# Rework of the HGRN readout normalisation: per-token mean square, standard deviation and scaling across TensorE, ScalarE and VectorE, with its semaphores and PE slot schedule

A Trainium2 kernel in raw Bass, reviewed for correctness before it was run.

## The reference

~~~python
import jax, jax.numpy as jnp
from jax import lax
import numpy as np
D_MODEL = 1024
BATCH = 1
SEQ = 1024
DEPTH = 2
CTX_LEN = 256
GRID_W = 64
HGRN_HEADS = 8
HGRN_HEAD_DIM = D_MODEL // HGRN_HEADS
CHUNK = 64
CONV_WIDTH = 3
FFN_HIDDEN = ((8 * D_MODEL + 3 * 256 - 1) // (3 * 256)) * 256
N_HGRN_LAYERS = (DEPTH + 1) // 2
N_CONV_LAYERS = DEPTH // 2
N_MOD = 6
EPS = 1e-6
F_FLOOR = 1e-6
kernel_name = "hybrid_hgrn2_shortconv_dit_trunk"
def _rmsnorm(x, w):
    xf = x.astype(jnp.float32)
    y = xf * lax.rsqrt(jnp.mean(xf * xf, axis=-1, keepdims=True) + EPS)
    return (y * w.astype(jnp.float32)).astype(x.dtype)
def _modulate(h, shift, scale):
    return h * (1 + scale) + shift
def _heads(t):
    return t.reshape(t.shape[:-1] + (HGRN_HEADS, HGRN_HEAD_DIM))
def _chunk_scan(q, k, v, log_f, s0):
    b, l, h, _ = q.shape
    dv = v.shape[-1]
    n = l // CHUNK
    def to_chunks(t):
        return t.astype(jnp.float32).reshape(b, n, CHUNK, h, t.shape[-1]).transpose(1, 0, 3, 2, 4)
    mask = jnp.tril(jnp.ones((CHUNK, CHUNK), dtype=bool))[:, :, None]
    def step(s, inp):
        qc, kc, vc, gc = inp
        cum = jnp.cumsum(gc, axis=2)
        o_inter = jnp.einsum("bhtk,bhkv->bhtv", qc * jnp.exp(cum), s)
        diff = cum[:, :, :, None, :] - cum[:, :, None, :, :]
        decay = jnp.where(mask, jnp.exp(jnp.where(mask, diff, 0.0)), 0.0)
        scores = jnp.einsum("bhtk,bhsk,bhtsk->bhts", qc, kc, decay)
        o = o_inter + jnp.einsum("bhts,bhsv->bhtv", scores, vc)
        last = cum[:, :, -1:, :]
        s_new = jnp.exp(last[:, :, 0, :])[..., None] * s + jnp.einsum(
            "bhsk,bhsv->bhkv", kc * jnp.exp(last - cum), vc)
        return s_new, o
    s_fin, o = lax.scan(step, s0, (to_chunks(q), to_chunks(k), to_chunks(v), to_chunks(log_f)))
    return o.transpose(1, 0, 3, 2, 4).reshape(b, l, h, dv), s_fin
def _forget_gates(z, lb):
    zf = z.astype(jnp.float32)
    f = lb + (1.0 - lb) * jax.nn.sigmoid(zf)
    log_f = jnp.log(jnp.maximum(f, F_FLOOR))
    k = (1.0 - lb) * jax.nn.sigmoid(-zf)
    return _heads(k), _heads(log_f)
def _direction(qc, vc, zc, ql, vl, zl, lb, s0):
    kc, lc = _forget_gates(zc, lb)
    kl, ll = _forget_gates(zl, lb)
    oc, s_ctx = _chunk_scan(qc, kc, vc, lc, s0)
    ol, _ = _chunk_scan(ql, kl, vl, ll, s_ctx)
    return oc, ol
def _readout(o, g, g_norm, w_out, dtype):
    o = o * lax.rsqrt(jnp.mean(o * o, axis=-1, keepdims=True) + EPS) * g_norm.astype(jnp.float32)
    o = o * jax.nn.silu(_heads(g.astype(jnp.float32)))
    return o.reshape(o.shape[:-2] + (HGRN_HEADS * HGRN_HEAD_DIM,)).astype(dtype) @ w_out
def _hgrn2_mixer(h, hc, w_in, w_out, g_norm, lb, need_ctx_out):
    lb = lb.astype(jnp.float32)
    q_scale = HGRN_HEAD_DIM ** -0.5
    ql, vl, zfl, zbl, gl = jnp.split(h @ w_in, 5, axis=-1)
    qc, vc, zfc, zbc, gc = jnp.split(hc @ w_in, 5, axis=-1)
    ql, qc = _heads(ql) * q_scale, _heads(qc) * q_scale
    vl, vc = _heads(vl), _heads(vc)
    s0 = jnp.zeros((h.shape[0], HGRN_HEADS, HGRN_HEAD_DIM, HGRN_HEAD_DIM), jnp.float32)
    def flip(t):
        return jnp.flip(t, axis=1)
    oc_f, ol_f = _direction(qc, vc, zfc, ql, vl, zfl, lb, s0)
    oc_b, ol_b = _direction(flip(qc), flip(vc), flip(zbc), flip(ql), flip(vl), flip(zbl), lb, s0)
    y = _readout(ol_f + flip(ol_b), gl, g_norm, w_out, h.dtype)
    yc = _readout(oc_f + flip(oc_b), gc, g_norm, w_out, hc.dtype) if need_ctx_out else None
    return y, yc
def _dwconv(u, w):
    pad = CONV_WIDTH // 2
    length = u.shape[1]
    up = jnp.pad(u, ((0, 0), (pad, CONV_WIDTH - 1 - pad), (0, 0)))
    out = up[:, 0:length] * w[0]
    for j in range(1, CONV_WIDTH):
        out = out + up[:, j:j + length] * w[j]
    return out
def _short_conv_mixer(h, w_in, w_conv, w_out, rows):
    b, l, d = h.shape
    gate_b, gate_c, xin = jnp.split(h @ w_in, 3, axis=-1)
    u = gate_c * xin
    if rows is None:
        y = _dwconv(u, w_conv)
    else:
        y = _dwconv(u.reshape(b * rows, GRID_W, d), w_conv).reshape(b, l, d)
    return (gate_b * y) @ w_out
def _swiglu(h, w_in, w_out):
    gate, up = jnp.split(h @ w_in, 2, axis=-1)
    return (jax.nn.silu(gate) * up) @ w_out
def setup_inputs(seed: int = 0) -> dict:
    key = jax.random.key(seed)
    ks = jax.random.split(key, 16)
    d = D_MODEL
    def nrm(k, shape, scale):
        return scale * jax.random.normal(k, shape, jnp.float32)
    return {
        "x": nrm(ks[0], (BATCH, SEQ, d), 1.0),
        "c": nrm(ks[1], (BATCH, d), 1.0),
        "ctx": nrm(ks[2], (BATCH, CTX_LEN, d), 1.0),
        "c_ctx": nrm(ks[3], (d,), 1.0),
        "ada_w": nrm(ks[4], (DEPTH, d, N_MOD * d), 0.5 * d ** -0.5),
        "ada_b": nrm(ks[5], (DEPTH, N_MOD * d), 0.01),
        "norm_w": 1.0 + nrm(ks[6], (DEPTH, 4, d), 0.05),
        "hgrn_w_in": nrm(ks[7], (N_HGRN_LAYERS, d, 5 * d), d ** -0.5),
        "hgrn_w_out": nrm(ks[8], (N_HGRN_LAYERS, d, d), d ** -0.5),
        "hgrn_gnorm": 1.0 + nrm(ks[9], (N_HGRN_LAYERS, HGRN_HEAD_DIM), 0.05),
        "hgrn_lb": 1.0 + nrm(ks[10], (N_HGRN_LAYERS, HGRN_HEADS * HGRN_HEAD_DIM), 0.5),
        "conv_w_in": nrm(ks[11], (N_CONV_LAYERS, d, 3 * d), d ** -0.5),
        "conv_w": nrm(ks[12], (N_CONV_LAYERS, CONV_WIDTH, d), CONV_WIDTH ** -0.5),
        "conv_w_out": nrm(ks[13], (N_CONV_LAYERS, d, d), d ** -0.5),
        "ffn_w_in": nrm(ks[14], (DEPTH, d, 2 * FFN_HIDDEN), d ** -0.5),
        "ffn_w_out": nrm(ks[15], (DEPTH, FFN_HIDDEN, d), FFN_HIDDEN ** -0.5),
    }
def reference(x, c, ctx, c_ctx, ada_w, ada_b, norm_w, hgrn_w_in, hgrn_w_out, hgrn_gnorm, hgrn_lb,
              conv_w_in, conv_w, conv_w_out, ffn_w_in, ffn_w_out):
    rows = x.shape[1] // GRID_W
    soft = jax.nn.softmax(hgrn_lb.astype(jnp.float32), axis=0)
    lower_bounds = jnp.cumsum(soft, axis=0) - soft[0]
    silu_c = jax.nn.silu(c)
    silu_cc = jax.nn.silu(c_ctx)
    for l in range(DEPTH):
        j = l // 2
        is_hgrn = l % 2 == 0
        need_ctx_out = l < DEPTH - 1
        mod = silu_c @ ada_w[l] + ada_b[l]
        sh1, sc1, g1, sh2, sc2, g2 = [m[:, None, :] for m in jnp.split(mod, N_MOD, axis=-1)]
        h = _modulate(_rmsnorm(x, norm_w[l, 0]), sh1, sc1)
        if is_hgrn or need_ctx_out:
            cmod = silu_cc @ ada_w[l] + ada_b[l]
            csh1, csc1, cg1, csh2, csc2, cg2 = jnp.split(cmod, N_MOD, axis=-1)
            hc = _modulate(_rmsnorm(ctx, norm_w[l, 0]), csh1, csc1)
        if is_hgrn:
            y, yc = _hgrn2_mixer(h, hc, hgrn_w_in[j], hgrn_w_out[j], hgrn_gnorm[j],
                                 lower_bounds[j], need_ctx_out)
        else:
            y = _short_conv_mixer(h, conv_w_in[j], conv_w[j], conv_w_out[j], rows)
            yc = _short_conv_mixer(hc, conv_w_in[j], conv_w[j], conv_w_out[j], None) if need_ctx_out else None
        x = x + g1 * _rmsnorm(y, norm_w[l, 1])
        hf = _modulate(_rmsnorm(x, norm_w[l, 2]), sh2, sc2)
        x = x + g2 * _rmsnorm(_swiglu(hf, ffn_w_in[l], ffn_w_out[l]), norm_w[l, 3])
        if need_ctx_out:
            ctx = ctx + cg1 * _rmsnorm(yc, norm_w[l, 1])
            hfc = _modulate(_rmsnorm(ctx, norm_w[l, 2]), csh2, csc2)
            ctx = ctx + cg2 * _rmsnorm(_swiglu(hfc, ffn_w_in[l], ffn_w_out[l]), norm_w[l, 3])
    return x
_drawn_inputs = setup_inputs
def setup_inputs(seed=0):
    import zlib
    import numpy as np
    out = dict(_drawn_inputs(seed))
    spreads = {}
    factors = {'ctx': 37.297, 'c_ctx': 26.881, 'hgrn_gnorm': 8.731}
    for name, (base, spread) in spreads.items():
        noise = np.random.default_rng([zlib.crc32(name.encode()), seed]).standard_normal(out[name].shape)
        drawn = base * np.exp(spread * noise) if base else spread * noise
        out[name] = __import__('jax').numpy.asarray(drawn.astype(out[name].dtype))
    for name, factor in factors.items():
        out[name] = (out[name] * factor).astype(out[name].dtype)
    return out
~~~

## The kernel before

This version passed the check below.

Parts that the change does not touch are left out, as marked.

~~~python
from contextlib import ExitStack
import concourse.bass as bass
from concourse import mybir
F32 = mybir.dt.float32
F32R = mybir.dt.float32r
U8 = mybir.dt.uint8
ACT = mybir.ActivationFunctionType
ALU = mybir.AluOpType
P = 128
D = 1024
KB = D // P
SEQ, CTX = 1024, 256
HALF = 512
QUARTER = 256
GRID_W = 64
HEADS = D // P
FFN = 2816
FFN_GROUPS = FFN // (2 * P)
LAT = SEQ // P
CCH = CTX // P
CHUNKS = CCH + LAT
ALL = CHUNKS * P
LEVELS = 7
EPS = 1e-6
F_FLOOR = 1e-6
FWD, BWD = 0, 1
HEAD_PARTS = (2, 3, 0, 1, 4)
HEAD_PANELS = len(HEAD_PARTS)
ADA_START = 16
ADA_GROUP = 4
G_FFN = HEADS
G_CONV = G_FFN + 4
FFN_HIDDEN_PANELS, FFN_OUT_PANELS = 4, 2
HEAD_ADA = ((), (0, 1), (), (2, 3), ())
CONV_ADA = ((0, 1), (2,), (3,))
N_HEADS = 0
N_HGRN_OUT = N_HEADS + HEADS * HEAD_PANELS
N_CONV = N_HGRN_OUT + KB
N_CONV_OUT = N_CONV + KB * 3
N_PANELS = N_CONV_OUT + KB
PAIRS = 2 * FFN_GROUPS
PRODUCTS = 7
M2, M4, M3, M5, M1, M7, M6 = range(PRODUCTS)
SUMMED = (M2, M5, M1, M7, M6)
GROUP_UNITS = 2 * PRODUCTS + 4
RAW_SLOTS = ((1, 2), (0, 1))
FFN_UNITS = GROUP_UNITS * FFN_GROUPS
FFN_PRODUCTS = PRODUCTS * PAIRS
FFN_RAWS = 6 * FFN_GROUPS
PAIR_COPIES, PAIR_ADDS = 4, 8
FIRST_ORDER = ((0, M2), (0, M4), (1, M2), (1, M4), (0, M3), (0, M5), (0, M1), (0, M7), (0, M6),
               (1, M3), (1, M5), (1, M1), (1, M7), (1, M6))
FIRST_COPIES = ((0, M2, 0), (0, M2, 1), (0, M4, 0), (1, M2, 0), (1, M2, 1), (1, M4, 0), (0, M3, 0), (1, M3, 0))
FIRST_ADDS = ((0, 1), (1, 1), (0, 2), (0, 3), (0, 4), (0, 5), (0, 6), (0, 7), (0, 8),
              (1, 2), (1, 3), (1, 4), (1, 5), (1, 6), (1, 7), (1, 8))
COPIES = ((M2, 0), (M2, 1), (M4, 0), (M3, 0))
X_SUMS = ((M4, 0, 0), (M4, 0, 1), (M4, 1, 0), (M4, 1, 1), (M3, 2, 0), (M3, 2, 1), (M1, 2, 0), (M1, 2, 1),
          (M3, 3, 0), (M3, 3, 1), (M1, 3, 0), (M1, 3, 1), (M7, 2, 0), (M7, 2, 1), (M7, 3, 0), (M7, 3, 1))
X_PARTS = ((M2, 0, 0), (M4, 0, 0), (M2, 0, 1), (M4, 0, 1), (M2, 1, 0), (M4, 1, 0), (M2, 1, 1), (M4, 1, 1),
# ... lines 60 to 63 left out
O_HEADS = 0
O_CONV = O_HEADS + 2 * HEADS * HEAD_PANELS
O_END = O_CONV + 6 * KB
SCAN_BANKS = (4, 5)
U_V, U_DIAG, U_LEVEL, U_KF, U_KVF, U_KB, U_KVB, U_O, U_BC = 0, 3, 5, 19, 22, 25, 28, 31, 33
SCAN_USES = 35
ACT_EVACS = 9
SCORE_EVACS = 14
LAST = LEVELS - 1
STATE_OPS = 9
SCAN_STEPS = 1 + 5 * LEVELS
STATE_AT = (4, 8, 9)
PARTIALS = 16 * (FFN_GROUPS - 1)
CTX_Q = 4
TURNS = ([(q, f) for f in range(4) for q in (0, 1)] + [(CTX_Q, f) for f in range(4)]
# ... lines 79 to 81 left out
NORMED = ((0, 1, 2, 3, 8, 9, 4, 5, 6, 7), tuple(range(LAT)))
# ... lines 83 to 129 left out
def scan_readers(use):
    if use < U_DIAG:
        return [("scan_evac", ACT_EVACS, use)]
    if use < U_LEVEL + 2 * LAST:
        return [("scores_evac", SCORE_EVACS, use - U_DIAG)]
    if use < U_KF:
        return [("last_scores", 4, 2 * (use - U_LEVEL - 2 * LAST) + 1)]
    if use < U_KVF:
        return [("scan_evac", ACT_EVACS, 3 + use - U_KF)]
    if use < U_KB:
        return [("state_f", STATE_OPS, STATE_AT[use - U_KVF] - 1)]
    if use < U_KVB:
        return [("scan_evac", ACT_EVACS, 6 + use - U_KB)]
    if use < U_O:
        return [("state_b", STATE_OPS, STATE_AT[use - U_KVB] - 1)]
    if use < U_BC:
        return [("o_gated", 2, use - U_O)]
    return [("mix_ready", 2, use - U_BC)]
def early(half, m):
    return (KB - 1) * half + m if m < KB - 1 else 2 * (KB - 1) + half
def pick(t, i):
    return t[i] if isinstance(i, int) else t[bass.ds(i, 1)].rearrange("o p n -> (o p) n")
def state_chunks(d):
    if d == FWD:
        return list(range(CHUNKS - 1))
    return list(range(CCH - 1, -1, -1)) + list(range(CHUNKS - 1, CCH, -1))
def build_trunk(nc, x, ctx, cond, ada, ada_bias, norm_w, lb_raw, gnorm, conv_w,
                w_hgrn_in, w_hgrn_out, w_conv_in, w_conv_out, w_ffn_in, w_ffn_out, out):
    base = (nc.sbuf_base + 31) // 32 * 32
    kept = nc.dram_tensor("kept", (LAT, P, D), F32, kind="Internal").ap()
# ... lines 160 to 242 left out
    small_at = [215.5]
    def small(name, n):
        t = at(name, small_at[0], [P, n])
        small_at[0] += (4 * n + 31) // 32 * 32 / 1024
# ... lines 247 to 254 left out
    nw = small("nw", 8 * KB)
    lbr = small("lbr", KB)
    lb_exp = small("lb_exp", 3 * KB)
    lb = small("lb", KB)
    one_minus_lb = small("one_minus_lb", KB)
    q_scale = small("q_scale", KB)
    head_scale = small("head_scale", 1)
    gn = small("gn", 1)
    cw = small("cw", 3 * KB)
    in_scale = small("in_scale", 5 * KB)
    out_scale = small("out_scale", 4 * KB)
    eps = small("eps", 1)
    y_squares, y_std, y_rstd = small("y_squares", LAT), small("y_std", LAT), small("y_rstd", LAT)
    x_squares, x_std, x_rstd = (small("x_squares", LAT + CCH), small("x_std", LAT + CCH),
                                small("x_rstd", LAT + CCH))
    ovar = small("ovar", 2 * LAT)
    orstd = small("orstd", LAT)
    ada_acc = at("ada_acc", small_at[0], [P, HALF])
    ada_half = at("ada_half0", small_at[0] + 2, [P, HALF]), at("ada_half1", 212, [P, HALF])
    out_row = small("out_row", D)
    diag_start = at("diag_start", 211, [P, 6, P])
    diag = at("diag", 212, [P, 4, P])
    assert base + (small_at[0]) * 1024 <= nc.sbuf_usable_end
    ctx_mgr = ExitStack()
    with ctx_mgr:
        psum = ctx_mgr.enter_context(nc.psum_tensor("psum", [P, 8 * HALF], F32))
        names = """panel_loaded0 panel_loaded1 w_hi_done panel_split panel_started
            gemm_full gemm_evac ctx_full ctx_evac
            ada_first0 ada_first1 ada_first2 ada_first3 start_step ada_loaded0 ada_loaded1 ada_step ada_first_done ada_summed ada_evac
            cond_zeroed ada_row_full ada_row_evac
            small_loaded x_loaded0 x_loaded1 x_loaded2 x_loaded3 ctx_loaded stored
            masks_f32 consts silu_done cmod_done params
            y_squared y_std_done y_rstd_done x_squared x_std_done x_rstd_done diag_done
            turned modulated modulated_v h_hi_done h_ready
            proj_full proj_evac y_scaled x_updated row_full row_ready
            sigmoids gates_done diag_ready scan_f scan_b k_merged scan_full scan_evac scores_evac last_scores state_f state_b
            gate_sig head_scaled gs_ready o_squared o_gated o_sum_full ovar_done orstd_ready mix_ready mods_ready
            mix_hi mix_split
            hidden_done hidden_hi_done hidden_ready partial_full partial_evac
            conv_done conv_hi conv_lo ada_half0 ada_half1 kept0 kept1 kept2 kept3
            raw_loaded0 raw_loaded1 raw_loaded2 unit_summed unit_hi unit_ready unit_started
            product_full c_copied c_added gate_ready
            x_summed x_hi x_ready x6_summed x6_hi x6_ready""".split()
        S = {n: ctx_mgr.enter_context(nc.semaphore(n)) for n in names}
        scan_sem = [S["scan_f"], S["scan_b"]]
        state_sem = [S["state_f"], S["state_b"]]
        credit = {n: c for n, c in (("scan_evac", ACT_EVACS), ("scores_evac", SCORE_EVACS), ("last_scores", 4),
                                    ("state_f", STATE_OPS), ("state_b", STATE_OPS), ("o_squared", 2),
                                    ("o_gated", 2), ("mix_ready", 2))}
        def bank(i, a=0, b=HALF):
            return psum[:, i * HALF + a:i * HALF + b]
        ada_row_out = [bank(0), bank(1)]
        ada_first_out = bank(3, 0, 2 * ADA_START)
        ctx_out = bank(6, 0, CTX)
        ada_out = bank(7, 0, ADA_GROUP)
        o_sum_out = bank(7, 64, 64 + LAT)
        def turned_to(low, inst, t):
            q, f = turns(inst)[t]
            rows = slice(2 * f, 2 * f + 2)
            if q == CTX_Q:
                return (hc_hi, hc_lo)[low][:, rows, :]
            if inst == 0:
                return (h_hi, h_lo)[low][:, rows, q * QUARTER:(q + 1) * QUARTER]
            return conv_h[low][q // 2][:, rows, q % 2 * QUARTER:(q % 2 + 1) * QUARTER]
        def b_rows(f, q, j, second):
            return raw_b[f][:, 4 * second + 2 * j:4 * second + 2 * j + 2, q * QUARTER:(q + 1) * QUARTER]
        def x_part(f, kind, q, j, which):
            return xs[f][kind][which][:, 2 * j:2 * j + 2, q % 2 * QUARTER:(q % 2 + 1) * QUARTER]
# ... lines 323 to 330 left out
        def unit_terms(up, gate, kind):
            a11, a12 = (ffn_raw[:, gate, i * HALF:(i + 1) * HALF] for i in range(2))
            a21, a22 = (ffn_raw[:, up, i * HALF:(i + 1) * HALF] for i in range(2))
            return {M2: (a21, a22, ALU.add), M4: (a22, None, None), M3: (a11, None, None), M5: (a11, a12, ALU.add),
                    M1: (a11, a22, ALU.add), M7: (a12, a22, ALU.subtract), M6: (a21, a11, ALU.subtract)}[kind]
        def out_part(part, slots):
            return ffn_raw[:, slots[part // 2], part % 2 * HALF:(part % 2 + 1) * HALF]
        def hidden_of(block):
# ... lines 339 to 344 left out
        def stream(inst, block):
# ... lines 346 to 349 left out
            return xt_end[0][:, block, :] if inst == 2 else xt_slots[inst // 2][block % 4][:, :]
        def chunk(t, c):
            return t[:, c * P:(c + 1) * P]
        def cols_of(half):
            return slice(half * HALF, (half + 1) * HALF)
        def lat(t):
# ... lines 356 to 363 left out
        Q_HALF, K_HALF = (1, 0), (0, 1)
# ... lines 365 to 371 left out
        def _(sp):
# ... lines 373 to 441 left out
            for r in range(6):
                panel(N_HGRN_OUT + r, r % 2, w_hgrn_out[r])
            sp.wait_ge(S["mix_ready"], credit["mix_ready"] + 2 * HEADS)
            for tb in range(2):
                stream_load(0, tb)
# ... lines 447 to 540 left out
        def _(pool):
            pool.memset(ones[:, :], 1.0).then_inc(S["consts"], 1)
            pool.memset(zero[:, :], 0.0).then_inc(S["consts"], 1)
            pool.memset(ident[:, :], 0.0).then_inc(S["consts"], 1)
            pool.memset(eps[:, :], EPS).then_inc(S["consts"], 1)
            pool.memset(cond_pad[:, :, :], 0.0).then_inc(S["cond_zeroed"], 1)
            pool.wait_ge(S["consts"], 4)
# ... lines 548 to 593 left out
            mix_low(1)
            pool.wait_ge(S["scan_full"], HEADS * SCAN_USES + (U_O + 2))
            for r in range(4, KB):
                split_to(N_HGRN_OUT + r, r % 2, hgrn_rows[r])
            def ffn_units(f):
# ... lines 599 to 628 left out
                if f == 0:
                    pool.wait_ge(S["mix_ready"], credit["mix_ready"] + 2 * HEADS)
                else:
                    pool.wait_ge(S["conv_lo"], 2 * KB)
# ... lines 633 to 710 left out
        def _(pe):
# ... lines 712 to 776 left out
            def out_rows(sub):
                pe.wait_ge(S["mods_ready"], 2 * sub + 1)
                for kb in range(KB):
                    c = sub * KB + kb
# ... lines 781 to 827 left out
            def scan_use(hh, use):
                earlier = [u for u in range(use) if u % 2 == use % 2]
                if earlier:
                    for name, per_head, idx in scan_readers(earlier[-1]):
                        pe.wait_ge(S[name], hh * per_head + (credit[name] + idx + 1))
                else:
                    before = [u for u in range(SCAN_USES) if u % 2 == use % 2][-1]
                    for name, per_head, idx in scan_readers(before):
                        pe.wait_ge(S[name], hh * per_head + (credit[name] - per_head + idx + 1))
                return SCAN_BANKS[use % 2]
            def transposes(hh, use, src, chunks):
                b = scan_use(hh, use)
                for j, c in enumerate(chunks):
                    mm = pe.transpose(bank(b, j * P, (j + 1) * P), src[:, c * P:(c + 1) * P], ident[:, :])
                mm.then_inc(S["scan_full"], 1)
            def v_transposes(hh, part):
                if part == 0:
# ... lines 845 to 847 left out
            def diagonal(hh, part):
                pe.wait_ge(S["diag_ready"], hh + 1)
                b = scan_use(hh, U_DIAG + part)
                for c in range(4 * part, 4 * part + 4):
                    mm = pe.matmul(bank(b, (c % 4) * P, (c % 4 + 1) * P), chunk(k_sum, c), chunk(q, c),
                                   start=True, stop=True)
                mm.then_inc(S["scan_full"], 1)
            def level(hh, i, part):
                b = scan_use(hh, U_LEVEL + 2 * i + part)
# ... lines 857 to 859 left out
                for c in range(4 * part, 4 * part + 4):
                    mm = pe.matmul(bank(b, (c % 4) * P, (c % 4 + 1) * P), chunk(k_both, c),
                                   both(q_all, c * P, 1 << i), start=True, stop=True)
                mm.then_inc(S["scan_full"], 1)
            def key_transposes(hh, d, part):
                if part == 0:
                    pe.wait_ge(scan_sem[d], hh * SCAN_STEPS + SCAN_STEPS)
                transposes(hh, (U_KF, U_KB)[d] + part, k[d], state_chunks(d)[4 * part:4 * part + 4])
            def key_values(hh, d, part):
                pe.wait_ge(S["scan_evac"], hh * ACT_EVACS + (ACT_EVACS + 3 + 3 * d + part + 1))
                b = scan_use(hh, (U_KVF, U_KVB)[d] + part)
                for j, c in enumerate(state_chunks(d)[4 * part:4 * part + 4]):
                    mm = pe.matmul(bank(b, j * P, (j + 1) * P), k_tok[:, 4 * part + j, :], v_tok[:, c, :],
                                   start=True, stop=True)
                mm.then_inc(S["scan_full"], 1)
            def outputs(hh, part):
                pe.wait_ge(S["scores_evac"], hh * SCORE_EVACS + 2 * SCORE_EVACS)
                pe.wait_ge(S["last_scores"], hh * 4 + (credit["last_scores"] + 4))
                for d in (FWD, BWD):
                    pe.wait_ge(state_sem[d], hh * STATE_OPS + 2 * STATE_OPS)
                b = scan_use(hh, U_O + part)
                for c in range(4 * part, 4 * part + 4):
                    dst = bank(b, (c % 4) * P, (c % 4 + 1) * P)
                    pe.matmul(dst, v_tok[:, CCH + c, :], scores[:, c, :], start=True, stop=False)
                    pe.matmul(dst, state[FWD][:, c, :], chunk(qd[FWD], c), start=False, stop=False)
                    mm = pe.matmul(dst, state[BWD][:, c, :], chunk(qd[BWD], c), start=False, stop=True)
                mm.then_inc(S["scan_full"], 1)
            def output_sums(hh):
                pe.wait_ge(S["o_squared"], hh * 2 + (credit["o_squared"] + 2))
                for c in range(LAT):
                    mm = pe.matmul(o_sum_out[:, c:c + 1], chunk(o_sq, c), ones[:, :], start=True, stop=True)
                mm.then_inc(S["o_sum_full"], 1)
            def output_rstd(hh, part):
                pe.wait_ge(S["orstd_ready"], hh + 1)
                b = scan_use(hh, U_BC + part)
                for c in range(4 * part, 4 * part + 4):
                    mm = pe.matmul(bank(b, (c % 4) * P, (c % 4 + 1) * P),
                                   orstd[:, c:c + 1].broadcast_to([P, P]), ident[:, :], start=True, stop=True)
                mm.then_inc(S["scan_full"], 1)
            def rows_products(f, dst, place, c, kb, tb, first, last):
                hi, lo = place
                tokens, cols = slice(tb % 4 * P, (tb % 4 + 1) * P), cols_of(c)
                of_hi, of_lo = (part[tb // 4][:, kb, tokens] for part in mix_halves[f])
                begin = pe.matmul(dst, of_hi, hi[:, cols], start=first, stop=False)
                pe.matmul(dst, of_hi, lo[:, cols], start=False, stop=False)
                return begin, pe.matmul(dst, of_lo, hi[:, cols], start=False, stop=last)
            def projection_rows(f, kb, n0, places):
                panel_begin(n0 + kb)
                for tb in range(2):
                    for c in range(2):
                        begin, mm = rows_products(f, bank(2 * tb + c), places[kb], c, kb, tb, kb == 0, kb == KB - 1)
# ... lines 911 to 934 left out
            def head(gemm_of, parity, scan_of, first=False):
# ... lines 936 to 968 left out
                def steps():
                    if hg is None:
                        yield from out_start()
                        while True:
                            yield
                    for i in range(HEAD_PANELS):
                        if first and i < 2:
                            if i == 0:
                                first_pair()
                            continue
                        n, o = hg * HEAD_PANELS + (N_HEADS + i), hg * 10 + (O_HEADS + 2 * i)
                        yield from gemm_blocks(n, o, ring[(parity + i) % 2], (parity + i) % 2, normed_half)
                        if i in (0, 1, 3):
                            context_block(i, {0: 0, 1: 1, 3: 2}[i])
                    if hs is not None:
                        pe.wait_ge(S["ovar_done"], hs * 2 + 1)
                    ada_sums(hg)
                it = steps()
                def slots(n):
                    for _ in range(n):
                        next(it)
                if hs is not None:
                    slots(7)
                    for part in range(3):
                        v_transposes(hs, part)
                        slots(1)
                    slots(4)
                    diagonal(hs, 0)
                    slots(1)
                    diagonal(hs, 1)
                    slots(1)
                    for i in range(LEVELS):
                        for part in range(2):
                            level(hs, i, part)
                            slots(2 + part)
                    slots(3)
                    for d in (FWD, BWD):
                        for part in range(3):
                            key_transposes(hs, d, part)
                            slots(1)
                        for part in range(3):
                            key_values(hs, d, part)
                            slots(1)
                    slots(4)
                    for part in range(2):
                        outputs(hs, part)
                        slots(1)
                    slots(1)
                    output_sums(hs)
                    slots(5)
                    for part in range(2):
                        output_rstd(hs, part)
                        slots(1)
                if hg is not None:
                    for _ in it:
                        pass
            head(0, 0, None, first=True)
            with pe.Fori(0, HEADS // 2 - 1) as i:
                head(i * 2 + 1, 1, i * 2)
                head(i * 2 + 2, 0, i * 2 + 1)
            head(HEADS - 1, 1, HEADS - 2)
            head(None, 0, HEADS - 1)
            for kb in range(4, KB):
                pe.wait_ge(S["mix_split"], early(0, kb) + 1)
                for _ in projection_rows(0, kb, N_HGRN_OUT, hgrn_rows):
# ... lines 1034 to 1191 left out
        def _(act):
# ... lines 1193 to 1258 left out
                    act.wait_ge(S[f"raw_loaded{slot}"], count + 16 * (FFN_RAWS // 3) * f)
                    copy(unit[0][:, :], unit_terms(up, gate, kind)[0], "unit_hi")
            def first_high(f, k):
                u, kind = FIRST_ORDER[k]
                if kind in SUMMED:
                    unit_high(f, k, units[k % 4], kind, 2 * u, 1 - u, summed_after(f, u, kind), None)
                else:
                    slot, count = ((0, 16), (2, 16))[u] if kind == M4 else ((1, 16), (0, 32))[u]
                    unit_high(f, k, units[k % 4], kind, 2 * u, 1 - u,
                              FFN_UNITS * f + k - 2 if k >= 4 else None, (slot, count))
            act.sem_inc(S["gemm_evac"], 4)
            act.sem_inc(S["ctx_evac"], 1)
            for name in ("scan_evac", "last_scores", "o_squared"):
                act.sem_inc(S[name], credit[name])
            act.wait_ge(S["small_loaded"], 16 * 6)
            copy(silu_cond[:, :], cond_in[:, :], "silu_done", ACT.Silu)
            act.wait_ge(S["cond_zeroed"], 1)
            copy(cond_pad[:, :, 0:2], cond_in[:, :].rearrange("p (k c) -> p k c", c=2), "silu_done", ACT.Silu)
            copy(lb_exp[:, 0:KB], lbr[:, :], "params", ACT.Copy)
            act.wait_ge(S["params"], 2)
            copy(lb_exp[:, KB:2 * KB], lb_exp[:, KB:2 * KB], "params", ACT.Exp)
            def start_rows(i):
                act.wait_ge(S["ada_row_full"], i + 1)
                copy(ada_turn[:, i, :], ada_row_out[i], "ada_row_evac")
            constants()
# ... lines 1284 to 1316 left out
            def head(gemm_of, scan_of, parity):
# ... lines 1318 to 1322 left out
                def evacuate_ctx(ci, dst):
                    act.wait_ge(S["ctx_full"], hg * 3 + (ci + 1))
                    copy(dst, ctx_out, "ctx_evac")
                def cols(t, half, off=0):
                    return t[:, off + half * HALF:off + (half + 1) * HALF]
                def scan_bank(use):
                    act.wait_ge(S["scan_full"], hs * SCAN_USES + (SCAN_USES + use + 1))
                    return SCAN_BANKS[use % 2]
                def chunks_out(use, dst, n):
# ... lines 1332 to 1336 left out
                if hs is not None:
                    act.wait_ge(S["gemm_evac"], hs * 10 + (4 + O_HEADS + 4))
                    act.wait_ge(S["ctx_evac"], hs * 3 + 3)
                    act.wait_ge(S["scan_full"], hs * SCAN_USES + SCAN_USES)
                    for d in (FWD, BWD):
                        copy(gates[d][:, :], z[d][:, :], "sigmoids", ACT.Sigmoid)
# ... lines 1343 to 1350 left out
                    if hg is None:
                        act.wait_ge(S["gemm_full"], O_CONV)
                        act.wait_ge(S["mix_ready"], credit["mix_ready"] + 2 * (KB - 1))
                        for half in range(2):
                            for m in range(KB - 1):
                                copy(mix_halves[0][0][half][:, m, :], mix[:, m, cols_of(half)], "mix_hi")
                def merge_keys(i, part):
                    if i == 0:
                        act.wait_ge(S["gates_done"], hs * 4 + 5)
                        act.wait_ge(S["scan_full"], hs * SCAN_USES + (SCAN_USES + U_DIAG + 2))
                    else:
                        act.wait_ge(S["scan_full"], hs * SCAN_USES + (SCAN_USES + U_LEVEL + 2 * i - 2 + part + 1))
                    for d in (FWD, BWD):
                        if i > 0:
# ... lines 1365 to 1393 left out
                if hg is not None:
                    if hs is not None:
                        act.wait_ge(S["scan_full"], hs * SCAN_USES + (SCAN_USES + U_DIAG + 2))
                        act.wait_ge(S["scan_b"], hs * SCAN_STEPS + 1)
                    act.wait_ge(S["head_scaled"], hg + 1)
                    evacuate(2, 0, cols(q, 0), scale=head_scale[:, 0:1])
                merge_level(5)
# ... lines 1401 to 1415 left out
                    for part in range(3):
                        key_tokens(BWD, part)
                if hg is not None:
                    if hs is not None:
                        act.wait_ge(S["scan_full"], hs * SCAN_USES + (SCAN_USES + U_V + 3))
                    for half in range(2):
                        evacuate(3, half, cols(v_t, half, CTX))
                    evacuate_ctx(2, v_t[:, 0:CTX])
                if hs is not None:
                    for part in range(2):
                        b = scan_bank(U_O + part)
                        copy(cols(o_sq, part), bank(b), "o_squared", ACT.Square)
                    act.wait_ge(S["ovar_done"], hs * 2 + 2)
                    copy(orstd[:, :], ovar[:, LAT:2 * LAT], "orstd_ready", ACT.Sqrt)
                if hg is not None:
                    if hs is not None:
                        act.wait_ge(S["gs_ready"], hs + 1)
                    for half in range(2):
                        evacuate(4, half, cols(g, half))
            head(0, None, 0)
            with act.Fori(0, HEADS // 2 - 1) as i:
                head(i * 2 + 1, i * 2, 1)
                head(i * 2 + 2, i * 2 + 1, 0)
            head(HEADS - 1, HEADS - 2, 1)
            head(None, HEADS - 1, 0)
            for half in range(2):
                act.wait_ge(S["mix_ready"], credit["mix_ready"] + 2 * (KB - 1) + half + 1)
                copy(mix_halves[0][0][half][:, KB - 1, :], mix[:, KB - 1, cols_of(half)], "mix_hi")
            def out_row_copy(sub):
                act.wait_ge(S["row_full"], sub + 1)
                act.wait_ge(S["x_updated"], LAT * sub)
                copy(out_row[:, :], psum[:, 4 * HALF:6 * HALF], "row_ready")
            def projection(sub, inst):
                f = sub // 2
                out_row_copy(sub)
                act.wait_ge(S["mods_ready"], 2 * inst)
                for tb in range(LAT):
                    if tb >= 3 and tb % 2 == 1:
# ... lines 1454 to 1464 left out
            def ffn(f):
# ... lines 1466 to 1520 left out
                def group_high(u, k, slot, l, loads):
# ... lines 1522 to 1531 left out
                    else:
                        out_high(unit, l - 2 * PRODUCTS, (2, 0), freed, (loads + 48, loads + 64))
                def out_high(unit, part, slots, freed, counts):
                    act.wait_ge(S["unit_started"], freed)
                    act.wait_ge(S[f"raw_loaded{slots[part // 2]}"], counts[part // 2] + 16 * (FFN_RAWS // 3) * f)
                    copy(unit[0][:, :], out_part(part, slots), "unit_hi")
                def next_highs(u, k, slot, loads):
# ... lines 1539 to 1573 left out
                if f == 0:
                    act.wait_ge(S["mods_ready"], 4)
                for tb in range(LAT):
                    if f == 0 and tb in (4, 6):
# ... lines 1578 to 1625 left out
        def _(dve):
            V = nc.vector
            def tt(dst, a, b, op, sem):
                V.tensor_tensor(dst, a, b, op).then_inc(S[sem], 1)
            for name in ("scores_evac", "state_f", "state_b", "o_gated", "mix_ready"):
# ... lines 1631 to 1639 left out
            dve.wait_ge(S["params"], 3)
            V.reciprocal(inv, e).then_inc(S["params"], 1)
            dve.wait_ge(S["params"], 4)
            tt(e, e, inv, ALU.mult, "params")
# ... lines 1644 to 1650 left out
            def x_norm(inst, block):
                n = D0[inst] + normed(inst).index(block)
                c = slice(block, block + 1)
                dve.wait_ge(S["x_std_done"], n + 1)
                V.reciprocal(x_rstd[:, c], x_std[:, c]).then_inc(S["x_rstd_done"], 1)
                dve.wait_ge(S["x_rstd_done"], n + 1)
                i = normed(inst).index(block)
# ... lines 1658 to 1678 left out
            def y_scale(sub, tb):
                n = LAT * sub + tb
                dve.wait_ge(S["y_std_done"], n + 1)
                V.reciprocal(y_rstd[:, tb:tb + 1], y_std[:, tb:tb + 1]).then_inc(S["y_rstd_done"], 1)
                dve.wait_ge(S["y_rstd_done"], n + 1)
                return y_rstd[:, tb:tb + 1]
# ... lines 1685 to 1723 left out
            dve.wait_ge(S["cmod_done"], 2)
            def weigh(dst, scale, weights, sem):
                V.scalar_tensor_tensor(dst, scale, 1.0, weights, ALU.add, ALU.mult).then_inc(S[sem], 1)
            weigh(in_scale[:, 0:KB], mods[:, KB:2 * KB], nw[:, 0:KB], "cmod_done")
            weigh(in_scale[:, 4 * KB:5 * KB], cmods[:, KB:2 * KB], nw[:, 0:KB], "cmod_done")
# ... lines 1729 to 1774 left out
            def head(gemm_of, scan_of):
                hg, hs = gemm_of, scan_of
                def scan_bank(use):
                    dve.wait_ge(S["scan_full"], hs * SCAN_USES + (SCAN_USES + use + 1))
                    return SCAN_BANKS[use % 2]
                def q_and_totals(d):
# ... lines 1781 to 1810 left out
                def scale_of_head():
                    V.tensor_copy(head_scale[:, :], q_scale[:, bass.ds(hg, 1)]).then_inc(S["head_scaled"], 1)
                def states(d, part):
                    order = state_chunks(d)
# ... lines 1815 to 1830 left out
                if hs is not None:
# ... lines 1832 to 1836 left out
                        dve.wait_ge(S["gates_done"], hs * 4 + (2 * d + 2))
                        V.tensor_scalar(gates[d][:, :], gates[d][:, :], F_FLOOR, None, ALU.max
                                        ).then_inc(S["gates_done"], 1)
                    dve.wait_ge(S["sigmoids"], hs * 4 + 4)
                    if hg is not None:
                        scale_of_head()
                    dve.wait_ge(S["gates_done"], hs * 4 + 5)
                    tt(k_sum[:, :], lat(k[FWD]), lat(k[BWD]), ALU.add, "diag_ready")
                    q_and_totals(FWD)
                    q_and_totals(BWD)
                    own = mix[:, bass.ds(hs, 1), :]
                    dve.wait_ge(S["gate_sig"], hs + 1)
                    tt(own, own, g[:, :].unsqueeze(1), ALU.mult, "gs_ready")
                    for part in range(2):
                        use = scan_bank(U_DIAG + part)
                        tt(scores[:, 4 * part:4 * part + 4, :], bank(use).rearrange("p (c t) -> p c t", t=P),
                           ident[:, :].unsqueeze(1).broadcast_to([P, 4, P]), ALU.mult, "scores_evac")
                    for i in range(LEVELS):
                        decay_level(i)
                        if hg is not None and i == 3:
                            for a in range(2):
                                ada_rows(hg, a)
                    for d in (FWD, BWD):
                        for part in range(3):
                            states(d, part)
                    if hg is not None:
                        for a in range(2, ADA_GROUP):
                            ada_rows(hg, a)
                    dve.wait_ge(S["gs_ready"], hs + 1)
                    for part in range(2):
                        use = scan_bank(U_O + part)
                        half = own[:, :, part * HALF:(part + 1) * HALF]
                        dve.wait_ge(S["o_squared"], hs * 2 + (credit["o_squared"] + part + 1))
                        tt(half, bank(use).unsqueeze(1), half, ALU.mult, "o_gated")
                    dve.wait_ge(S["o_sum_full"], hs + 1)
                    V.tensor_scalar(ovar[:, 0:LAT], o_sum_out, 1.0 / P, EPS, ALU.mult, ALU.add
                                    ).then_inc(S["ovar_done"], 1)
                    dve.wait_ge(S["ovar_done"], hs * 2 + 1)
                    V.reciprocal(ovar[:, LAT:2 * LAT], ovar[:, 0:LAT]).then_inc(S["ovar_done"], 1)
                    for part in range(2):
                        use = scan_bank(U_BC + part)
                        half = own[:, :, part * HALF:(part + 1) * HALF]
                        V.scalar_tensor_tensor(half, half, gn[:, 0:1], bank(use).unsqueeze(1), ALU.mult, ALU.mult
                                               ).then_inc(S["mix_ready"], 1)
                elif hg is not None:
                    scale_of_head()
                    for a in range(ADA_GROUP):
                        ada_rows(hg, a)
                if hg is not None:
                    ada_bias_add(hg)
            head(0, None)
            with dve.Fori(0, HEADS // 2 - 1) as i:
                head(i * 2 + 1, i * 2)
                head(i * 2 + 2, i * 2 + 1)
            head(HEADS - 1, HEADS - 2)
            head(None, HEADS - 1)
            dve.wait_ge(S["ada_evac"], HEADS)
            tt(out_scale[:, 0:KB], mods[:, 2 * KB:3 * KB], nw[:, KB:2 * KB], ALU.mult, "mods_ready")
            weigh(in_scale[:, KB:2 * KB], mods[:, 4 * KB:5 * KB], nw[:, 2 * KB:3 * KB], "mods_ready")
            tt(out_scale[:, KB:2 * KB], mods[:, 5 * KB:6 * KB], nw[:, 3 * KB:4 * KB], ALU.mult, "mods_ready")
            def ffn(f):
# ... lines 1898 to 1911 left out
                def hidden_part(u, block, half):
# ... lines 1913 to 1919 left out
                    dve.wait_ge(S["hidden_done"], done)
                    V.tensor_copy(hi[:, cols], up).then_inc(S["hidden_hi_done"], 1)
                    dve.wait_ge(S["hidden_hi_done"], done)
                    tt(lo[:, cols], up, hi[:, cols], ALU.subtract, "hidden_ready")
# ... lines 1924 to 2013 left out
            for half in range(2):
                dve.wait_ge(S["mix_hi"], early(half, KB - 1) + 1)
                hi, lo = mix_halves[0][0][half], mix_halves[0][1][half]
                tt(lo[:, KB - 1, :], mix[:, KB - 1, cols_of(half)], hi[:, KB - 1, :], ALU.subtract, "mix_split")
            dve.wait_ge(S["mods_ready"], 3)
            projection(0, 1)
            ffn(0)
# ... lines 2021 to 2059 left out
def kernel(x, c, ctx, c_ctx, ada_w, ada_b, norm_w, hgrn_w_in, hgrn_w_out, hgrn_gnorm, hgrn_lb,
# ... lines 2061 to 2090 left out
    aps = {n: nc.dram_tensor("in_" + n, v.shape, mybir.dt.from_np(v.dtype), kind="ExternalInput").ap()
           for n, v in arrays.items()}
    out = nc.dram_tensor("out", (LAT, P, D), F32, kind="ExternalOutput").ap()
# ... lines 2094 to 2097 left out
~~~

## The change

The readout's RMS factor is now formed directly in the layout where it is used. One matmul per half, with a broadcast ones matrix as the stationary operand, sums `o_sq` over the 128 head features and leaves that sum on every partition. ScalarE applies `Sqrt` with scale 1/P and the `eps` bias, writing back into `o_sq`; VectorE inverts that in place and multiplies the gated output. The `gn` weight moves into the earlier gate product, so the column sums, the small `ovar` and `orstd` tiles and the second broadcast matmul all go away.

~~~diff
--- before.py
+++ after.py
@@ -143,9 +143,9 @@
     if use < U_O:
         return [("state_b", STATE_OPS, STATE_AT[use - U_KVB] - 1)]
     if use < U_BC:
         return [("o_gated", 2, use - U_O)]
-    return [("mix_ready", 2, use - U_BC)]
+    return [("ostd_ready", 2, use - U_BC)]
 def early(half, m):
     return (KB - 1) * half + m if m < KB - 1 else 2 * (KB - 1) + half
 def pick(t, i):
     return t[i] if isinstance(i, int) else t[bass.ds(i, 1)].rearrange("o p n -> (o p) n")
@@ -266,10 +266,8 @@
     eps = small("eps", 1)
     y_squares, y_std, y_rstd = small("y_squares", LAT), small("y_std", LAT), small("y_rstd", LAT)
     x_squares, x_std, x_rstd = (small("x_squares", LAT + CCH), small("x_std", LAT + CCH),
                                 small("x_rstd", LAT + CCH))
-    ovar = small("ovar", 2 * LAT)
-    orstd = small("orstd", LAT)
     ada_acc = at("ada_acc", small_at[0], [P, HALF])
     ada_half = at("ada_half0", small_at[0] + 2, [P, HALF]), at("ada_half1", 212, [P, HALF])
     out_row = small("out_row", D)
     diag_start = at("diag_start", 211, [P, 6, P])
@@ -287,9 +285,9 @@
             y_squared y_std_done y_rstd_done x_squared x_std_done x_rstd_done diag_done
             turned modulated modulated_v h_hi_done h_ready
             proj_full proj_evac y_scaled x_updated row_full row_ready
             sigmoids gates_done diag_ready scan_f scan_b k_merged scan_full scan_evac scores_evac last_scores state_f state_b
-            gate_sig head_scaled gs_ready o_squared o_gated o_sum_full ovar_done orstd_ready mix_ready mods_ready
+            gate_sig head_scaled gs_ready o_squared o_gated ostd_ready orstd_ready mix_ready mods_ready
             mix_hi mix_split
             hidden_done hidden_hi_done hidden_ready partial_full partial_evac
             conv_done conv_hi conv_lo ada_half0 ada_half1 kept0 kept1 kept2 kept3
             raw_loaded0 raw_loaded1 raw_loaded2 unit_summed unit_hi unit_ready unit_started
@@ -299,16 +297,15 @@
         scan_sem = [S["scan_f"], S["scan_b"]]
         state_sem = [S["state_f"], S["state_b"]]
         credit = {n: c for n, c in (("scan_evac", ACT_EVACS), ("scores_evac", SCORE_EVACS), ("last_scores", 4),
                                     ("state_f", STATE_OPS), ("state_b", STATE_OPS), ("o_squared", 2),
-                                    ("o_gated", 2), ("mix_ready", 2))}
+                                    ("o_gated", 2), ("mix_ready", 2), ("ostd_ready", 2))}
         def bank(i, a=0, b=HALF):
             return psum[:, i * HALF + a:i * HALF + b]
         ada_row_out = [bank(0), bank(1)]
         ada_first_out = bank(3, 0, 2 * ADA_START)
         ctx_out = bank(6, 0, CTX)
         ada_out = bank(7, 0, ADA_GROUP)
-        o_sum_out = bank(7, 64, 64 + LAT)
         def turned_to(low, inst, t):
             q, f = turns(inst)[t]
             rows = slice(2 * f, 2 * f + 2)
             if q == CTX_Q:
@@ -883,20 +880,13 @@
                     pe.matmul(dst, v_tok[:, CCH + c, :], scores[:, c, :], start=True, stop=False)
                     pe.matmul(dst, state[FWD][:, c, :], chunk(qd[FWD], c), start=False, stop=False)
                     mm = pe.matmul(dst, state[BWD][:, c, :], chunk(qd[BWD], c), start=False, stop=True)
                 mm.then_inc(S["scan_full"], 1)
-            def output_sums(hh):
-                pe.wait_ge(S["o_squared"], hh * 2 + (credit["o_squared"] + 2))
-                for c in range(LAT):
-                    mm = pe.matmul(o_sum_out[:, c:c + 1], chunk(o_sq, c), ones[:, :], start=True, stop=True)
-                mm.then_inc(S["o_sum_full"], 1)
-            def output_rstd(hh, part):
-                pe.wait_ge(S["orstd_ready"], hh + 1)
+            def output_sums(hh, part):
+                pe.wait_ge(S["o_squared"], hh * 2 + (credit["o_squared"] + part + 1))
                 b = scan_use(hh, U_BC + part)
-                for c in range(4 * part, 4 * part + 4):
-                    mm = pe.matmul(bank(b, (c % 4) * P, (c % 4 + 1) * P),
-                                   orstd[:, c:c + 1].broadcast_to([P, P]), ident[:, :], start=True, stop=True)
-                mm.then_inc(S["scan_full"], 1)
+                pe.matmul(bank(b), ones[:, 0:1].broadcast_to([P, P]), o_sq[:, cols_of(part)], start=True, stop=True
+                          ).then_inc(S["scan_full"], 1)
             def rows_products(f, dst, place, c, kb, tb, first, last):
                 hi, lo = place
                 tokens, cols = slice(tb % 4 * P, (tb % 4 + 1) * P), cols_of(c)
                 of_hi, of_lo = (part[tb // 4][:, kb, tokens] for part in mix_halves[f])
@@ -979,10 +969,8 @@
                         n, o = hg * HEAD_PANELS + (N_HEADS + i), hg * 10 + (O_HEADS + 2 * i)
                         yield from gemm_blocks(n, o, ring[(parity + i) % 2], (parity + i) % 2, normed_half)
                         if i in (0, 1, 3):
                             context_block(i, {0: 0, 1: 1, 3: 2}[i])
-                    if hs is not None:
-                        pe.wait_ge(S["ovar_done"], hs * 2 + 1)
                     ada_sums(hg)
                 it = steps()
                 def slots(n):
                     for _ in range(n):
@@ -1013,13 +1001,11 @@
                     for part in range(2):
                         outputs(hs, part)
                         slots(1)
                     slots(1)
-                    output_sums(hs)
-                    slots(5)
                     for part in range(2):
-                        output_rstd(hs, part)
-                        slots(1)
+                        output_sums(hs, part)
+                        slots(3)
                 if hg is not None:
                     for _ in it:
                         pass
             head(0, 0, None, first=True)
@@ -1267,9 +1253,9 @@
                     unit_high(f, k, units[k % 4], kind, 2 * u, 1 - u,
                               FFN_UNITS * f + k - 2 if k >= 4 else None, (slot, count))
             act.sem_inc(S["gemm_evac"], 4)
             act.sem_inc(S["ctx_evac"], 1)
-            for name in ("scan_evac", "last_scores", "o_squared"):
+            for name in ("scan_evac", "last_scores", "o_squared", "ostd_ready"):
                 act.sem_inc(S[name], credit[name])
             act.wait_ge(S["small_loaded"], 16 * 6)
             copy(silu_cond[:, :], cond_in[:, :], "silu_done", ACT.Silu)
             act.wait_ge(S["cond_zeroed"], 1)
@@ -1424,10 +1410,12 @@
                 if hs is not None:
                     for part in range(2):
                         b = scan_bank(U_O + part)
                         copy(cols(o_sq, part), bank(b), "o_squared", ACT.Square)
-                    act.wait_ge(S["ovar_done"], hs * 2 + 2)
-                    copy(orstd[:, :], ovar[:, LAT:2 * LAT], "orstd_ready", ACT.Sqrt)
+                    for part in range(2):
+                        b = scan_bank(U_BC + part)
+                        act.activation(cols(o_sq, part), bank(b), ACT.Sqrt, bias=eps[:, 0:1], scale=1.0 / P
+                                       ).then_inc(S["ostd_ready"], 1)
                 if hg is not None:
                     if hs is not None:
                         act.wait_ge(S["gs_ready"], hs + 1)
                     for half in range(2):
@@ -1845,9 +1833,10 @@
                     q_and_totals(FWD)
                     q_and_totals(BWD)
                     own = mix[:, bass.ds(hs, 1), :]
                     dve.wait_ge(S["gate_sig"], hs + 1)
-                    tt(own, own, g[:, :].unsqueeze(1), ALU.mult, "gs_ready")
+                    V.scalar_tensor_tensor(own, own, gn[:, 0:1], g[:, :].unsqueeze(1), ALU.mult, ALU.mult
+                                           ).then_inc(S["gs_ready"], 1)
                     for part in range(2):
                         use = scan_bank(U_DIAG + part)
                         tt(scores[:, 4 * part:4 * part + 4, :], bank(use).rearrange("p (c t) -> p c t", t=P),
                            ident[:, :].unsqueeze(1).broadcast_to([P, 4, P]), ALU.mult, "scores_evac")
@@ -1867,18 +1856,15 @@
                         use = scan_bank(U_O + part)
                         half = own[:, :, part * HALF:(part + 1) * HALF]
                         dve.wait_ge(S["o_squared"], hs * 2 + (credit["o_squared"] + part + 1))
                         tt(half, bank(use).unsqueeze(1), half, ALU.mult, "o_gated")
-                    dve.wait_ge(S["o_sum_full"], hs + 1)
-                    V.tensor_scalar(ovar[:, 0:LAT], o_sum_out, 1.0 / P, EPS, ALU.mult, ALU.add
-                                    ).then_inc(S["ovar_done"], 1)
-                    dve.wait_ge(S["ovar_done"], hs * 2 + 1)
-                    V.reciprocal(ovar[:, LAT:2 * LAT], ovar[:, 0:LAT]).then_inc(S["ovar_done"], 1)
                     for part in range(2):
-                        use = scan_bank(U_BC + part)
                         half = own[:, :, part * HALF:(part + 1) * HALF]
-                        V.scalar_tensor_tensor(half, half, gn[:, 0:1], bank(use).unsqueeze(1), ALU.mult, ALU.mult
-                                               ).then_inc(S["mix_ready"], 1)
+                        dve.wait_ge(S["ostd_ready"], hs * 2 + (credit["ostd_ready"] + part + 1))
+                        rstd = o_sq[:, part * HALF:(part + 1) * HALF]
+                        V.reciprocal(rstd, rstd).then_inc(S["orstd_ready"], 1)
+                        dve.wait_ge(S["orstd_ready"], hs * 2 + part + 1)
+                        tt(half, half, rstd.unsqueeze(1), ALU.mult, "mix_ready")
                 elif hg is not None:
                     scale_of_head()
                     for a in range(ADA_GROUP):
                         ada_rows(hg, a)
~~~

## The check

The check is the build for the chip, then a run in the instruction-level simulator with its race detector on. The run must end, and the outputs must be finite and agree with the reference within bounds. The ways it can end:

A. it passes
B. a data race: two accesses to the same memory (SBUF, PSUM or DRAM) that nothing orders, a PSUM bank conflict among them
C. a semaphore race: a wait that different increments can meet, or an increment or clear that is not ordered with a wait and can change what the wait sees
D. deadlock or hang: instructions wait on each other for ever, whether the build finds the cycle, the simulator stops, or the run times out
E. NaN or inf turns up in an output or on the way
F. wrong values: finite, but they differ from the reference by more than the check allows
G. a read of memory that was never written or still holds another tile's data, or an access out of bounds
H. the build refuses the kernel: no space, an operand or instruction that the hardware rules do not allow, or a check of the builder such as low-precision accumulation
I. the chip stops the program with an error

## The review, before the run

**Scan banks.** U_BC is uses 33 and 34, so part 0 takes bank 5 and part 1 takes bank 4.
- `scan_use` for 33 and 34 finds uses 31 and 32 and waits on `o_gated` parts 0 and 1.
- ScalarE also reads those U_O banks for `Square`. VectorE waits on `o_squared` before `o_gated`, so both readers are done before PE overwrites.
- The only reader of U_BC is now the `Sqrt`, and `scan_readers` names its semaphore, `ostd_ready`.
- The Trainium skill's "PSUM — Partial Sum Buffer" makes two engines on one bank and quadrant an error. Every overlap here is on different banks.

**`ostd_ready` counts.** ScalarE gives a credit of 2, then 2 per head.
- The next head's uses 1 and 0 wait for `hh*2 + 1` and `hh*2 + 2`. For hh=0 the credit meets both. For hh=1 they are 3 and 4, exactly head 0's two increments.
- VectorE waits for `hs*2 + 2 + part + 1`, the matching increment. All increments come from one engine in order.

**Other counts.**
- `orstd_ready` is raised and awaited on VectorE only, twice a head, against `hs*2 + part + 1`.
- `mix_ready` keeps its credit and two increments per head, so the later waits still fit.
- `scan_full` still gets 35 per head.

**`o_sq` within a head.**
- `Square` writes it, and PE reads a half after `o_squared` reaches `hs*2 + 2 + part + 1`.
- `Sqrt` overwrites that half after `scan_full` for U_BC+part.
- VectorE inverts after `ostd_ready` and multiplies after `orstd_ready`. The Trainium skill's "VectorE: DVE Perf Modes" asks for such a wait between dependent instructions on that engine, and it is present.

**`half` between `o_gated` and the last multiply.** No direct wait stands there. The chain is `o_gated`, PE `scan_use`, `scan_full`, `Sqrt`, `ostd_ready`, VectorE. It closes per part.

**`o_sq` across heads.** The next `Square` waits for U_O, and PE's `outputs` waits for all of that head's `state_f` and `state_b`. VectorE issues those after the previous head's `mix_ready` multiply, so the old reads are over.

**Removed waits.**
- PE no longer waits for `ovar_done` before `ada_sums`. Beside a head's scan, bank 7 now holds only `ada_out`. PE has already waited for `o_gated`, which follows `ada_bias_add` of the previous group and all `ada_rows` of this one.
- PE no longer learns of `mix_ready` at the next head's first uses. The only VectorE work from `o_gated` to `mix_ready` touches `own` and `o_sq`.
- After the last head, `out_rows` reuses banks 4 and 5 behind `mods_ready`. VectorE raises it after waiting for both `ostd_ready` increments.

**Deadlock.** `output_sums(part)` needs `o_squared` and `o_gated`, neither of which needs later PE work. ScalarE now holds the g evacuation until part 1. PE reaches part 1 after three more slots of panel 4, whose banks were freed when panel 2 was evacuated. Slots per head fall from 80 to 79; the drain loop takes the remainder.

**Shapes and hardware rules.** Output `[P, 512]` fills one bank. A step-0 stationary operand was already used for `orstd`, and `o_sq` was already paired with `ones`. `gn` is `[P, 1]` over features, matching `own`. Dropping the small tiles moves later ones down by 96 bytes, so 32-byte alignment holds.

**Numerics.** `sqrt(sum/128 + eps)` then reciprocal equals the reference's rsqrt, and applying `gn` earlier only commutes a product. The Trainium skill's "ScalarE: Activation LUTs" gives `func(scale * in + bias)`, so eps lands inside the root.

**Least trust.** `o_sq` now lives until VectorE's final multiply, and its placement is not shown. If it shared bytes with `gates`, `k` or `g`, ScalarE could overwrite it early: the next head's sigmoids wait for `scan_full` and the g evacuation for `gs_ready`, but neither waits for `mix_ready`. Sharing with `k_tok` or `k_both` would be safe. The Pool splits after U_O cannot cover it, because it was already live there in the version that passed. The separate `gs_ready` wait just before g is rewritten also suggests that g is its own buffer.

Chances: A 78, B 12, C 1, D 3, E 1, F 2, G 1, H 2, I 0.
Forecast: A.

## The result

The version passed the check. It also gave the right result on a Trainium2 chip.

## Why

No run with a part left out is shown. The pass and the right result on the chip decide the outcome; the reasons below come from the printed code.

**The scan banks.** The reader of the last two uses changed from VectorE to ScalarE, and the table follows: `return [("ostd_ready", 2, use - U_BC)]`. Use 33 sits in bank 5 and use 34 in bank 4. Before writing them, PE waits for `o_gated` of uses 31 and 32. VectorE raises that only after `o_squared`, so the `Square` reads are over too.

The next head's use 0 looks back to use 34 and waits for `ostd_ready` at `hh*2 + 2`; use 1 looks back to use 33 and waits for `hh*2 + 1`. Had the entry named `o_squared`, no printed wait would have kept PE from starting the next head's transposes while `Sqrt` still read the bank (not run).

**The credit.** ScalarE adds `"ostd_ready"` to its starting increments. In code order on PE, head 0's use 0 comes before its uses 33 and 34. Without those increments, with the `credit` table still counting on 2, PE would wait at use 0 for an increment that ScalarE gives only after use 34: a deadlock (not run). With it, head 0 finds 2, and head 1 needs 3 and 4, exactly what head 0 adds.

**`o_sq` used three times.** ScalarE writes the squares and PE sums them. ScalarE overwrites the half with the deviation after `scan_full`, and VectorE inverts it after `ostd_ready`. The line `dve.wait_ge(S["orstd_ready"], hs * 2 + part + 1)` then separates the in-place reciprocal from the multiply. Without it, the multiply could read old values on the same engine (not run).

The next head's `Square` waits for U_O. PE's `outputs` waits for `state_f` and `state_b` of that head, which VectorE issues after the earlier multiply.

**The removed `ovar_done` wait.** It kept `ada_sums` from writing bank 7 while VectorE read `o_sum_out` there. That region no longer exists, so the conflict went with the wait. The `o_gated` wait before the second sum still follows the previous `ada_bias_add` and this head's `ada_rows` in VectorE's order.

**Progress.** ScalarE issues both `Sqrt` calls before it evacuates g. PE reaches the second sum without needing that evacuation if, as the credit of 4 on `gemm_evac` suggests, a block needs only the bank of four blocks earlier. The slot calls add up to 79 against 80 before, and the final `for _ in it` takes what is left.

**Numbers.** `ones[:, 0:1].broadcast_to([P, P])` as stationary operand puts the sum over all 128 features on every output partition, which is what an elementwise multiply with features on partitions needs. `scale=1.0 / P` and `bias=eps[:, 0:1]` put eps inside the root. A scale of 1 would have shrunk the normalised readout by about the root of 128 (not run); the reference's `_rmsnorm(y, norm_w[l, 1])` after `w_out` would undo most of such a uniform factor, so the final output need not show it. `gn` is one value per feature, so it commutes into the gate product.

**Not settled.** The address of `o_sq` and its neighbours is in lines left out. Its life now runs to VectorE's last multiply. The pass shows that no conflict was found in the run, but not which line keeps it apart. The panel slots and the first wait for `eps` on ScalarE are likewise not printed.

## On a chip

A simulator pass leaves open how closely the chip's `Sqrt` table follows the true root, since the ScalarE page named in the review gives that function a loose error budget and nothing shown says how the simulator computes it. Here the chip run also gave the right result, so within that run the point is closed. How much margin it had is not shown.

## The review in hindsight

The review was right. The step that decided it was taking each new reader to its semaphore: "The only reader of U_BC is now the `Sqrt`, and `scan_readers` names its semaphore, `ostd_ready`", followed by the counts "For hh=1 they are 3 and 4, exactly head 0's two increments."

It also asked of two of the deleted waits what they had protected. It found that beside a head's scan bank 7 "now holds only `ada_out`", and that the next head's first uses no longer imply the end of VectorE's work. For the second it checked two later uses, `o_sq` in the next head and banks 4 and 5 in `out_rows`.

Its doubt about the placement of `o_sq` was fair, because the lines that place it are left out. The run closed that doubt; no printed line could. One step is stated more firmly than the print allows: "three more slots of panel 4, whose banks were freed when panel 2 was evacuated" rests on how many slots a panel yields and what `gemm_blocks` waits for, neither of which is printed. The credit of 4 makes it likely.

## What to carry to other kernels

When the last reader of a shared PSUM bank moves to another engine, check that the table of readers, the starting credit and the next trip's waits all move to that engine's semaphore, and count the first two trips with numbers. For every wait that is deleted, name the memory it protected and show that the memory is gone or that another chain covers it. When a buffer is reused in place for a longer time, trace its last reader to the next trip's first writer.
